# A change to a kernel

A Trainium2 kernel in Tile. Each change is traced through the code before it is run; then its result is given, and at the end why.

## The inputs

From the reference program:

~~~python
D_MODEL = 1024
BATCH = 1
SEQ = 256
DEPTH = 1
HEAD_DIM = 64
SB_HEADS = 8
SB_WIDTH = SB_HEADS * HEAD_DIM
RWKV_HEADS = 8
RWKV_WIDTH = RWKV_HEADS * HEAD_DIM
DECAY_RANK = 64
ICLR_RANK = 64
GATE_RANK = 128
RWKV_COLS = 3 * RWKV_WIDTH + DECAY_RANK + ICLR_RANK + GATE_RANK
IN_COLS = 3 * SB_WIDTH + RWKV_COLS + 2 * D_MODEL
PLE_DIM = 256
N_EXPERTS = 32
TOP_K = 4
EXPERT_HIDDEN = D_MODEL
SWIGLU_LIMIT = 7.0
SWIGLU_ALPHA = 1.702
Q_BLOCK = 128
MOE_BLOCK = 256
RMS_EPS = 1e-5
GN_EPS = 64e-5
kernel_name = "hybrid_stickbreak_rwkv7_moe_block"
_drawn_inputs = setup_inputs
def setup_inputs(seed: int = 0) -> dict:
    key = jax.random.key(seed)
    ks = jax.random.split(key, 32)
    L, D, E, F = DEPTH, D_MODEL, N_EXPERTS, EXPERT_HIDDEN
    nrm = lambda k, shape, s: jax.random.normal(k, shape, jnp.float32) * s
    return {
        "x": nrm(ks[0], (BATCH, SEQ, D), 1.0),
        "p": nrm(ks[1], (L, BATCH, SEQ, PLE_DIM), 1.0),
        "mix_norm_g": 1.0 + nrm(ks[2], (L, D), 0.02),
        "w_in": nrm(ks[3], (L, D, IN_COLS), D ** -0.5),
        "rwkv_mu": jax.random.uniform(ks[4], (L, RWKV_COLS), jnp.float32),
        "rwkv_w0": jax.random.uniform(ks[5], (L, RWKV_WIDTH), jnp.float32, -4.0, 1.0),
        "rwkv_w_up": nrm(ks[6], (L, DECAY_RANK, RWKV_WIDTH), 0.5 * DECAY_RANK ** -0.5),
        "rwkv_a0": nrm(ks[7], (L, RWKV_WIDTH), 0.1),
        "rwkv_a_up": nrm(ks[8], (L, ICLR_RANK, RWKV_WIDTH), ICLR_RANK ** -0.5),
        "rwkv_g_up": nrm(ks[9], (L, GATE_RANK, RWKV_WIDTH), GATE_RANK ** -0.5),
        "rwkv_k_k": 0.85 + nrm(ks[10], (L, RWKV_WIDTH), 0.05),
        "rwkv_k_a": 1.0 + nrm(ks[11], (L, RWKV_WIDTH), 0.05),
        "rwkv_r_k": nrm(ks[12], (L, RWKV_HEADS, HEAD_DIM), 0.1),
        "rwkv_lnx_w": 1.0 + nrm(ks[13], (L, RWKV_WIDTH), 0.02),
        "rwkv_lnx_b": nrm(ks[14], (L, RWKV_WIDTH), 0.01),
        "w_out_a": nrm(ks[15], (L, SB_WIDTH, D), SB_WIDTH ** -0.5),
        "w_out_b": nrm(ks[16], (L, RWKV_WIDTH, D), RWKV_WIDTH ** -0.5),
        "w_out": nrm(ks[17], (L, D, D), D ** -0.5),
        "ffn_norm_g": 1.0 + nrm(ks[18], (L, D), 0.02),
        "router_w": nrm(ks[19], (L, D, E), D ** -0.5),
        "router_b": nrm(ks[20], (L, E), 0.01),
        "exp_w1": nrm(ks[21], (L, E, D, 2 * F), D ** -0.5),
        "exp_b1": nrm(ks[22], (L, E, 2 * F), 0.01),
        "exp_w2": nrm(ks[23], (L, E, F, D), F ** -0.5),
        "exp_b2": nrm(ks[24], (L, E, D), 0.01),
        "ple_norm_g": 1.0 + nrm(ks[25], (L, D), 0.02),
        "ple_gate_w": nrm(ks[26], (L, D, D), D ** -0.5),
        "ple_proj_w": nrm(ks[27], (L, PLE_DIM, D), PLE_DIM ** -0.5),
        "final_norm_g": 1.0 + nrm(ks[28], (D,), 0.02),
    }
def setup_inputs(seed=0):
    import zlib
    import numpy as np
    out = dict(_drawn_inputs(seed))
    spreads = {}
    factors = {'rwkv_lnx_w': 2.733,
     'rwkv_lnx_b': 8.764,
     'exp_b1': 8.0,
     'exp_b2': 8.0,
     'ple_norm_g': 47.72,
     'final_norm_g': 7.513}
    for name, (base, spread) in spreads.items():
        noise = np.random.default_rng([zlib.crc32(name.encode()), seed]).standard_normal(out[name].shape)
        drawn = base * np.exp(spread * noise) if base else spread * noise
        out[name] = __import__('jax').numpy.asarray(drawn.astype(out[name].dtype))
    for name, factor in factors.items():
        out[name] = (out[name] * factor).astype(out[name].dtype)
    return out
~~~

## The kernel

This version passes the check below. Parts that the changes do not touch are left out, as marked.

~~~python
import math
from contextlib import ExitStack
import concourse.bass as bass
import concourse.tile as tile
from concourse import mybir
from concourse.bass import ds
from concourse._compat import with_exitstack
F32 = mybir.dt.float32
F32R = mybir.dt.float32r
I32 = mybir.dt.int32
U32 = mybir.dt.uint32
AF = mybir.ActivationFunctionType
OP = mybir.AluOpType
AX = mybir.AxisListType
PSUM = bass.MemoryType.PSUM
P = 128
D = 1024
KT = 8
S = 256
TB = 2
NE = 32
TOPK = 4
CAP = 64
SBW = 512
GN_EPS = 64e-5
RMS_EPS = 1e-5
# ... lines 27 to 34 stand in the diff
ORDER = """
S12 D12 M12.0 M12.1 M12.2 M12.3 pc S8 S9 C0 M8.0 M8.1 C1 D8
M8.2 M8.3 L12.0 D9 L12.1 L8.1 W0 M9.0 M9.1 S6 L8.0 M9.2 D6 W1
W1e M9.3 L9.0 M6.0 L9.1 M6.1 W0e M6.2 S7 D7 A1 M6.3 sc1 A0
sc0 A1e L6.0 kn A0e S10 kp0 G0 kne G1 kp1 sc2 G0e D10
# ... lines 40 to 57 left out
R1 cu3 D17 U1 M17.2 ce2 ce3 M17.3 F1 av2 ae2 av3 ae3 S19
V1 Gp1 qk5 qk4 Gp2 qe4 qe5 sp4 sp5 Y1 E17 M18.0 gn1 D19
M19.0 gn0 D18 ch4 M19.1 M19.2 M19.3 cu4 ch5 M18.1 M18.2 S20 GAR cu5
ce4 ce5 M18.3 E18 gv av4 ae4 av5 ae5 qk6 qk7 M20.0 qe6 sp6
ch6 cu6 qe7 D20 M20.1 M20.2 sp7 gT Sa1 M20.3 Gp3 ch7 gw Sa0
# ... lines 63 to 70 stand in the diff
@with_exitstack
def tile_decoder_block(
    ctx: ExitStack,
    tc: tile.TileContext,
# ... lines 75 to 79 left out
):
    nc = tc.nc
    V, A, G, PE = nc.vector, nc.scalar, nc.gpsimd, nc.tensor
# ... lines 83 to 86 left out
    cst = ctx.enter_context(tc.tile_pool(name="cst", bufs=1))
    stream = ctx.enter_context(tc.tile_pool(name="stream", bufs=2))
    small = ctx.enter_context(tc.tile_pool(name="small", bufs=2))
# ... lines 90 to 92 left out
    def act(dst, src, fn, **kw):
        if fn in (AF.Exp, AF.Ln):
            if tables[0] != "ln exp":
                A.preload_act_table_set("natural_log_exp_and_others")
            tables[0] = "ln exp"
        elif fn in (AF.Sigmoid, AF.Tanh):
            tables[0] = None
        A.activation(dst, src, fn, **kw)
    def mm(o, l, r, start, stop):
        PE.matmul(o, l, r, start=start, stop=stop)
# ... lines 103 to 109 left out
    tiles, holder, banks, slabs = {}, {}, {}, {}
# ... lines 111 to 127 left out
            t = (pool or ap_).tile(shape, dtype, tag=tag, name=name.replace(".", "_"), bufs=bufs)
        h = holder.setdefault(tag, [])
        h.append(name)
        tiles[name] = (t, h, bufs)
        return t
    def T(name):
        t, h, bufs = tiles[name]
        assert name in h[-bufs:], "stale " + name
        return t
    x_sb = new("x_sb", "AR", [P, TB, D], pool=slot_p)
    xv = x.rearrange("(tb q) d -> q tb d", q=P)
    for tb in range(TB):
# ... lines 140 to 143 left out
    G.iota(d0, pattern=[[1, P]], base=0, channel_multiplier=-1,
           allow_small_or_imprecise_dtypes=True)
    ident = cst.tile([P, P], F32, name="ident")
    V.tensor_scalar(ident, d0, 0.0, None, op0=OP.is_equal)
# ... lines 148 to 154 left out
    w2v = exp_w2[0].rearrange("e (kk q i) c -> e q kk i c", kk=4, i=2)
    w2z = exp_w2[0, NX - 1].rearrange("(h a q i) c -> q h a i c", h=2, a=2, i=2)
# ... lines 157 to 159 left out
    keys = [u[1:] for u in order if u[0] == "S"]
    seq = [("o", 0, n, 0) for n in range(4)]
    for e in range(NX):
        w1p = [("w1", e, 0, k) for k in range(KT)]
# ... lines 164 to 173 stand in the diff
        if isinstance(k, str):
            if k[0] in "ab":
                return (wav if k[0] == "a" else wbv)[:, :, int(k[1]) * 512:(int(k[1]) + 1) * 512]
            return w_in_v[:, :, int(k) * 256:(int(k) + 1) * 256]
# ... lines 178 to 180 left out
        if k == "pw":
# ... lines 182 to 184 left out
        if k == "w2":
            if e == NX - 1:
# ... lines 187 to 189 left out
    slots = {"st": [], "wh": [], "wl": []}
    parts, nload = {}, [0]
    def add_slots(kind, pool, *names):
        slots[kind] += [(pool, n) for n in names]
    def slot_tile(kind, dtype):
        sl = slots[kind].pop(0)
        return sl[0].tile([P, 2048], dtype, tag=sl[1], name=sl[1], bufs=1), sl
    def pump():
        while slots["st"] and nload[0] < len(keys):
            k = keys[nload[0]]
            nload[0] += 1
            st, sl = slot_tile("st", F32)
            if k[0] == "po":
                parts[k] = {"st": (st, sl)}
                continue
            src = source(k)
            if len(src.shape) == 4:
                dst = st.rearrange("q (h i c) -> q h i c", h=2, i=2)
                for h in range(2):
                    nc.sync.dma_start(dst[:, h], src[:, h])
            else:
                nc.sync.dma_start(st.rearrange("q (a b) -> q a b", b=src.shape[2]), src)
            parts[k] = {"st": (st, sl), "b": src.shape[2]}
# ... lines 213 to 215 left out
        d["wh"] = slot_tile("wh", F32R)
# ... lines 217 to 220 left out
        d["wl"] = slot_tile("wl", F32R)
        (eng or V).tensor_tensor(d["wl"][0], d["st"][0], d["wh"][0].bitcast(F32), op=OP.subtract)
# ... lines 223 to 247 left out
        V.tensor_scalar(ms, ss, scale, eps, op0=OP.mult, op1=OP.add)
# ... lines 249 to 268 left out
    def z_tok(k, ps):
        for part in range(4):
# ... lines 271 to 273 left out
            ts_ = slice(tb * P, (tb + 1) * P)
# ... lines 275 to 283 left out
    def newb(name, tag):
        return new(name, tag, [P, 512], pool=pps, bufs={"z": 2, "r": 2, "t": 4}[tag])
# ... lines 286 to 290 left out
    def q3(ps):
        return ps.rearrange("q (a b) -> q a b", b=P)
    units, done = {}, set()
    def unit(name, needs=""):
        def reg(fn):
            units[name] = (fn, needs.split())
            return fn
        return reg
# ... lines 299 to 307 left out
    row = [0]
# ... lines 309 to 340 left out
    for tb in range(TB):
# ... lines 342 to 348 left out
    for k2 in range(4):
        for kt in (2 * k2, 2 * k2 + 1):
            act(hTH[:, kt, :], ps_n[k2][:, (kt % 2) * 256:(kt % 2 + 1) * 256], AF.Copy,
                         scale=pc0[:, kt:kt + 1])
# ... lines 353 to 358 left out
    def _():
        ps = newb("pcT", "r")
        PE.transpose(ps[:, 0:NROW], prow, ident[0:NROW, 0:NROW])
        V.tensor_copy(pc, ps[:, 0:NROW])
        V.tensor_scalar(omu, col("mu", 0, 14), -1.0, 1.0, op0=OP.mult, op1=OP.add)
        V.tensor_scalar(oka, col("ka", 0, 4), -1.0, 1.0, op0=OP.mult, op1=OP.add)
# ... lines 365 to 371 left out
    def half(t, c):
# ... lines 373 to 390 left out
        act(dst, pv, AF.Copy, scale=omu[:, m + i:m + i + 1])
        V.scalar_tensor_tensor(dst[:, 1:S], pv[:, 0:S - 1], col("mu", m + i), dst[:, 1:S],
                               op0=OP.mult, op1=OP.add)
    onesr = cst.tile([P, P], F32R, name="onesr")
# ... lines 395 to 400 left out
    def _():
        V.tensor_scalar(onesr, d0, 0.0, 1.0, op0=OP.mult, op1=OP.add)
        rowi = new("rowi", "e3", [P, P], I32)
        G.iota(rowi, pattern=[[0, P]], base=0, channel_multiplier=1)
        coli = new("coli", "e4", [P, P], I32)
        G.iota(coli, pattern=[[1, P]], base=0, channel_multiplier=0)
        V.tensor_tensor(rowi, rowi, coli, op=OP.bitwise_xor)
        V.tensor_copy(new("xg", "at0", [P, P]), rowi)
        V.tensor_scalar(blk, T("xg"), 64.0, None, op0=OP.is_lt)
    @unit("C1")
    def _():
        hcol = new("hcol", "e5", [64, 512])
        for i in range(2):
            G.iota(hcol[32 * i:32 * i + 32, :], pattern=[[1, 512]], base=0, channel_multiplier=-64,
                   allow_small_or_imprecise_dtypes=True)
        V.tensor_scalar(hsel, hcol, 0.0, None, op0=OP.is_ge)
        V.scalar_tensor_tensor(hsel, hcol, 64.0, hsel.bitcast(F32), op0=OP.is_lt, op1=OP.mult)
    @unit("C2")
    def _():
        for i in range(2):
            V.tensor_scalar(mask2[:, i, :], d0, 0.0, None, op0=(OP.is_gt if i == 0 else OP.is_ge))
    @unit("C3", "C0")
    def _():
        ltm = new("ltm", "qkv0", [P, P], bufs=2)
        V.tensor_scalar(lvl[:, 0, :], T("xg"), 2.0, None, op0=OP.is_lt)
        V.tensor_scalar(ltm, d0, 0.0, None, op0=OP.is_lt)
        V.tensor_tensor(T("xg"), T("xg"), ltm, op=OP.mult)
    @unit("C4", "C3")
    def _():
        for l in range(1, 7):
            V.tensor_scalar(lvl[:, l, :], T("xg"), float(2 ** l), None, op0=OP.is_ge)
    @unit("C5", "C4")
    def _():
        V.tensor_tensor(lvl[:, 1:6, :], lvl[:, 1:6, :], lvl[:, 2:7, :], op=OP.subtract)
    @unit("C6", "C5")
    def _():
        V.tensor_tensor(lvl[:, 1:7, :], lvl[:, 1:7, :], ident.unsqueeze(1).to_broadcast([P, 6, P]), op=OP.add)
    @unit("C7")
    def _():
        V.tensor_scalar(tri_ge, d0, 0.0, None, op0=OP.is_le)
    lo = new("lo", "e8", [P, 2, S])
    @unit("L12.0", "M12.3 pc")
    def _():
        lerp("z12", lo[:, 0, :], 12, 0)
        act(lo[0:64, 0, :], lo[0:64, 0, :], AF.Tanh)
    @unit("L12.1", "M12.3 pc")
    def _():
        lerp("z12", lo[:, 1, :], 12, 1)
        act(lo[:, 1, :], lo[:, 1, :], AF.Sigmoid)
# ... lines 450 to 465 left out
    def lora(which, c):
# ... lines 467 to 470 left out
        ps = newb(f"lora{which}{c}", "r")
        l_ = T("lo")
        for i in range(2):
            j = 2 * c + i
            o = ps[:, i * 256:(i + 1) * 256]
            cs = slice(j * P, (j + 1) * P)
# ... lines 477 to 483 left out
        ps = T(f"lora{which}{c}")
# ... lines 485 to 505 left out
    def mid_exp(c):
        if "Lm" not in tiles:
            e4("Lm", "e8")
        Lm, Ls, sg = half(T("Lm"), c), half(T("Ls"), c), half(T("sg"), c)
        V.tensor_tensor(blocks(Lm), blocks(Ls), blocks(Ls)[:, :, 63:64].to_broadcast([P, 4, P]), op=OP.subtract)
        V.tensor_tensor(sg, Lm, sg, op=OP.subtract)
# ... lines 512 to 516 left out
    def _():
        V.tensor_tensor(svx, T("Lm")[:, :, P - 1], T("Ls")[:, :, P + 63], op=OP.add)
# ... lines 519 to 521 left out
        act(half(T(name), c), half(T(src), c), AF.Exp, scale=scale)
# ... lines 523 to 527 left out
    def _():
        act(sv, svx, AF.Exp, scale=-CDEC)
    @unit("kn", "C0 L8.0 L8.1 L9.0 L9.1")
    def _():
        ps = newb("kn", "r")
        for tb in range(TB):
            for j in range(4):
                mm(ps[:, tb * 8 + 2 * j:tb * 8 + 2 * j + 2], T("kk2")[:, j, tb * P:(tb + 1) * P],
                   blk[:, 0:P:64], True, True)
    @unit("kne", "kn")
    def _():
        ssk = new("ssk", "hs", [P, 16], pool=small)
        V.tensor_scalar(ssk, T("kn")[:, 0:16], 1e-24, None, op0=OP.max)
        G.tensor_tensor(ssk, ssk, nhalf, op=OP.pow)
# ... lines 542 to 546 left out
        for tb in range(TB):
# ... lines 548 to 557 left out
    def _():
        tiles["kT"] = heads_T(T("ssk"), "kTp", "tH")
# ... lines 560 to 574 left out
        (G if ENG.get(eng, "V") == "G" else V).tensor_tensor(o, a, b, op=OP.mult)
# ... lines 576 to 596 left out
    def gram(tb, h):
# ... lines 598 to 601 left out
        cs = slice(tb * P, (tb + 1) * P)
        ps = newb(f"gm{tb}{h}p", "t")
# ... lines 604 to 611 left out
    for tb in range(TB):
# ... lines 613 to 618 left out
        ps = newb(f"vt{tb}", "t")
# ... lines 620 to 624 left out
        ps = newb(f"bk{i}", "t")
# ... lines 626 to 628 left out
    for tb in range(TB):
# ... lines 630 to 638 left out
        ps = newb(f"bo{c}", "t")
# ... lines 640 to 669 left out
        ps = newb(f"lx{l}{tb}{hf}", "t")
# ... lines 671 to 675 left out
    def lev_t(l, tb, hf):
# ... lines 677 to 683 left out
        X = T(f"X{tb}")[:, hs, :]
# ... lines 685 to 697 left out
        for tb in range(TB):
# ... lines 699 to 708 left out
        ps = newb(f"R{tb}", "t")
# ... lines 710 to 720 left out
        ps = newb(f"U{tb}", "t")
# ... lines 722 to 726 left out
        ps = newb(f"F{tb}", "t")
# ... lines 728 to 734 left out
        ps = newb(f"V{tb}", "t")
# ... lines 736 to 739 left out
    def _():
        S1 = new("S1", "lvl", [P, 4, P])
        ps = newb("S1p", "t")
        for j in range(4):
            js = slice(j * P, (j + 1) * P)
            mm(ps[:, js], T("bktok")[:, 0, js], T("su")[:, 0, js], True, False)
            mm(ps[:, js], T("bktok")[:, 1, js], T("vtok")[:, 0, js], False, True)
        for j in range(4):
            V.scalar_tensor_tensor(S1[:, j, :], ps[:, j * P:(j + 1) * P], sv[:, j:j + 1], blk,
                                   op0=OP.mult, op1=OP.mult)
# ... lines 750 to 752 left out
        ps = newb(f"Y{tb}", "t")
# ... lines 754 to 763 left out
    for tb in range(TB):
# ... lines 765 to 773 left out
        ps = newb(f"gn{c}", "t")
# ... lines 775 to 779 left out
    def _():
        ps = newb("gv", "t")
        for tb in range(TB):
            for j in range(4):
                mm(ps[:, tb * 8 + 2 * j:tb * 8 + 2 * j + 2], T("sq")[:, j, tb * P:(tb + 1) * P],
                   blk[:, 0:P:64], True, True)
        vv = new("vv", "hs", [P, 16], pool=small)
        V.tensor_scalar(vv, ps[:, 0:16], 1.0 / 64, GN_EPS, op0=OP.mult, op1=OP.add)
        G.tensor_tensor(vv, vv, nhalf, op=OP.pow)
    @unit("gw", "gn0 gn1 gl0 gl1")
    def _():
        V.tensor_tensor(T("yc"), T("yc"), T("g"), op=OP.mult)
    @unit("gT", "gv kT")
    def _():
        tiles["gT"] = heads_T(T("vv"), "gTp", "mask2")
# ... lines 795 to 826 left out
        G.affine_select(d, d, pattern=[[0, 2], [1, P]], compare_op=OP.is_gt, fill=0.0, base=0, channel_multiplier=-1)
# ... lines 828 to 836 left out
        ps = att_bank(f"qk{h}", "r")
# ... lines 838 to 840 left out
        ps = T(f"qk{h}")
# ... lines 842 to 845 left out
        act(t, t, AF.Exp, scale=-1.0)
        act(t, t, AF.Ln, bias=1.0)
        V.scalar_tensor_tensor(t, z, 0.0, t, op0=OP.max, op1=OP.add)
# ... lines 849 to 853 left out
        (G if ENG.get(f"al{h}", "V") == "G" else V).tensor_tensor(tL, t, tH.bitcast(F32), op=OP.subtract)
    def att_cum(h):
        tH, tL = T(f"tH{h}"), T(f"tL{h}")
        ps = att_bank(f"cu{h}", "r")
# ... lines 858 to 870 left out
        ps = att_bank(f"av{h}", "r")
# ... lines 872 to 879 left out
        ps = T(f"av{h}")
# ... lines 881 to 889 left out
    def out_mm(w, c2, ps, yH, yL):
        wh, wl = w
        for i in range(2):
            o = ps[:, i * 256:(i + 1) * 256]
            cs = slice((2 * c2 + i) * P, (2 * c2 + i + 1) * P)
# ... lines 895 to 921 left out
        (G if ENG.get(f"me{c}", "G") == "G" else V).tensor_tensor(ga, ga, gb, op=OP.add)
# ... lines 923 to 933 left out
    sec = {}
    def more_slots(tag):
        add_slots("st", slot_p, tag)
        pump()
# ... lines 938 to 941 left out
    for tag, needs in (("p0", "lt610 lt611"), ("p1", "V0 lx610 lx611"), ("p2", "V1"), ("p3", "Y1"), ("AR", "Y1")):
        units["G" + tag] = ((lambda tag=tag: more_slots(tag)), needs.split())
    @unit("X", "oa0 oa1 oa2 oa3 go0 go1 M20.3 M19.3 M18.3 M17.3 M16.3 M15.3 M14.3 M13.3 M5.3 M4.3")
    def _():
        apool_cm.close()
        apB_cm.close()
        ex = sec["ex"] = ctx.enter_context(tc.tile_pool(name="ex", bufs=1, reuse_waits="tile"))
        st2 = ctx.enter_context(tc.tile_pool(name="st2", bufs=1, reuse_waits="tile"))
        add_slots("wh", st2, "wh2")
        acc = sec["acc"] = ex.tile([P, TB, D], F32, name="acc")
        for tb in range(TB):
            nc.sync.dma_start(acc[:, tb, :], xv[:, tb, :])
        y0, y1 = (ex.tile([P, 2, D], F32, tag=f"y{i}", name="xy") for i in range(2))
        gB = sec["gB"] = y0[:, 1, :]
        nc.sync.dma_start(gB, ffn_norm_g[0:1, :].partition_broadcast(P))
        rb = sec["rb"] = ex.tile([P, NE], F32, name="rb")
        nc.sync.dma_start(rb, router_b[0:1, :].partition_broadcast(P))
        rw = sec["rw"] = ex.tile([P, KT, NE], F32, tag="rw", name="rw")
        nc.sync.dma_start(rw, router_w[0].rearrange("(kt q) e -> q kt e", q=P))
# ... lines 961 to 969 stand in the diff
        sec["xg"] = [y0[:, 0, :], y1[:, 0, :]]
# ... lines 971 to 984 stand in the diff
        V.tensor_scalar(sec["triur"], d1, 0.0, None, op0=OP.is_gt)
    @unit("rw", "X")
# ... lines 987 to 1005 stand in the diff
        ps = T(f"zw{c}")
        w = w_part(seq[c], part)
        for tb in range(TB):
            o = ps[:, tb * 256:(tb + 1) * 256]
            ts_ = slice(tb * P, (tb + 1) * P)
            for kt in range(KT):
                lH, lL = mH[kt // 2][:, kt % 2, ts_], mL[kt // 2][:, kt % 2, ts_]
# ... lines 1013 to 1015 left out
                else:
                    mm(o, lH, w[:, kt, :], False, tb == 1 and kt == KT - 1)
        if part == 1:
            used(seq[c])
            if c == 3:
                slots["st"] += slots["wh"] + slots["wl"]
                pump()
    def wout_add(c):
        cs = slice(c * 256, (c + 1) * 256)
        V.tensor_tensor(sec["acc"][:, :, cs], sec["acc"][:, :, cs], T(f"zw{c}").rearrange("q (a b) -> q a b", b=256),
                        op=OP.add)
    def wout_sq(c):
        cs = slice(c * 256, (c + 1) * 256)
        for tb in range(TB):
            sqj = sec["ex"].tile([P, 256], F32, tag="oh", name="sqj")
            act(sqj, sec["acc"][:, tb, cs], AF.Square, accum_out=sec["ss4"][:, tb, c:c + 1])
    def wout_xg(c):
        cs = slice(c * 256, (c + 1) * 256)
        for tb in range(TB):
            G.tensor_tensor(sec["xg"][tb][:, cs], sec["acc"][:, tb, cs], sec["gB"][:, cs], op=OP.mult)
    def wout_T(c):
        ps = newb(f"xT{c}", "t")
        for i in range(2):
            for tb in range(TB):
                PE.transpose(ps[:, i * 256 + tb * P:i * 256 + (tb + 1) * P],
                             sec["acc"][:, tb, (2 * c + i) * P:(2 * c + i + 1) * P], ident)
    def logits(c):
        if c == 0:
            for tb in range(TB):
                newb(f"lg{tb}", "r")
        for kt in (2 * c, 2 * c + 1):
            for tb in range(TB):
                mm(T(f"lg{tb}")[:, 0:NE], sec["xT"][:, kt, tb * P:(tb + 1) * P], sec["rw"][:, kt, :], kt == 0, kt == KT - 1)
    for c in range(4):
        for tb in range(TB):
            units[f"w{c}{tb}"] = ((lambda c=c, tb=tb: wout(c, tb)), ([f"q{c}", f"w{c}0"] if tb else [f"Q{c}", "X"]) + [f"ml{i}" for i in range(4)])
# ... lines 1052 to 1055 left out
        units[f"wu{c}"] = ((lambda c=c: copy(f"wu{c}", flat(sec["xT"][:, 2 * c:2 * c + 2, :]), T(f"xT{c}"))), [f"wt{c}"])
        units[f"lg{c}"] = ((lambda c=c: logits(c)), [f"wu{c}", f"lg{c - 1}" if c else "rw"])
    for n in range(4):
        units[f"Q{n}"] = ((lambda n=n: high(seq[n])), [f"Q{n - 1}" if n else "X"])
        units[f"q{n}"] = ((lambda n=n: low(seq[n])), [f"Q{n}"] + ([f"q{n - 1}"] if n else []))
    def emit(order):
        for name in order:
            fn, needs = units[name]
            for n in needs:
                assert n in done, (name, n)
            assert name not in done, name
            fn()
            done.add(name)
# ... lines 1069 to 1080 stand in the diff
    pro.close()
    eb = ctx.enter_context(tc.tile_pool(name="eb", bufs=1, side="right", reuse_waits="tile"))
    add_slots("st", eb, "st10")
    pump()
    hf = eb.tile([P, TB, D], F32, tag="hf", name="hf")
    rt = ex.tile([P, 4, TB, NE], F32, tag="rw", name="rt")
    lg, slot, Wg, wov_g = (rt[:, i] for i in range(4))
    mx = ex.tile([P, TB, 8], F32, name="mx")
    ix = ex.tile([P, TB, 8], U32, name="ix")
    for tb in range(TB):
        V.scalar_tensor_tensor(lg[:, tb, :], lgp[tb][:, 0:NE], rs[:, tb:tb + 1], rb, op0=OP.mult, op1=OP.add)
    for tb in range(TB):
# ... lines 1093 to 1099 stand in the diff
        V.max_index(ix[:, tb, :], mx[:, tb, :], lg[:, tb, :])
    gt = ex.tile([P, TB, TOPK], F32, name="gt")
    V.tensor_tensor(gt, mx[:, :, 0:TOPK], mx[:, :, 0:1].to_broadcast([P, TB, TOPK]), op=OP.subtract)
    act(gt, gt, AF.Exp)
    ixf = ex.tile([P, TB, TOPK], F32, name="ixf")
    V.tensor_copy(ixf, ix[:, :, 0:TOPK])
    oh = ex.tile([P, TB * TOPK, NE], F32, tag="oh", name="oh")
    V.tensor_tensor(oh, iota32.unsqueeze(1).to_broadcast([P, TB * TOPK, NE]),
                    ixf.rearrange("q b k -> q (b k)").unsqueeze(2).to_broadcast([P, TB * TOPK, NE]),
                    op=OP.is_equal)
    mask = ex.tile([P, TB, NE], F32R, name="mask")
    V.tensor_reduce(mask, oh.rearrange("q (b k) e -> q b e k", k=TOPK), axis=AX.X, op=OP.max)
    warm(bank("z", 2), WARM[0])
    rkp = bank("t", 4)
    mm(rkp[:, 0:NE], sec["triur"], mask[:, 0, :], True, True)
    mm(rkp[:, NE:2 * NE], sec["triur"], mask[:, 1, :], True, False)
    mm(rkp[:, NE:2 * NE], onesr, mask[:, 0, :], False, True)
    rkc = bank("t", 4)
    mm(rkc[:, 0:NE], onesr, mask[:, 0, :], True, False)
    mm(rkc[:, 0:NE], onesr, mask[:, 1, :], False, True)
    V.scalar_tensor_tensor(slot, rkp[:, 0:2 * NE].rearrange("q (b e) -> q b e", e=NE), 1.0, mask.bitcast(F32),
                           op0=OP.add, op1=OP.mult)
    cnt = small.tile([P, 1], F32, tag="cnt", name="cnt")
    V.tensor_reduce(cnt, rkc[:, 0:NE], axis=AX.X, op=OP.max)
    warm(bank("z", 2), WARM[1])
    pps_cm.close()
# ... lines 1126 to 1146 stand in the diff
    def gather_T(e):
        ps = xs_t[e] = xbank("m")
        for c in range(4):
            PE.transpose(ps[:, c * P:(c + 1) * P], xs_t[e, "s"][:, c * P:(c + 1) * P], ident)
    def gather_out(e):
        xp_t[e] = eb.tile([P, KT, CAP], F32, tag="xp", name="xp", bufs=2)
        act(xp_t[e].rearrange("q (n c) s -> q n c s", n=2), xs_t.pop(e).rearrange("q (c n s) -> q n c s", c=4, n=2),
            AF.Copy)
# ... lines 1155 to 1179 stand in the diff
        for c in range(2):
            ps = ps_t.pop(("gu", e, c)).rearrange("q (f two) -> q two f", two=2)
            o = gu_t[e][:, :, c * 256:(c + 1) * 256]
            if c == 0:
                act(o, ps, AF.Copy)
            else:
                V.tensor_copy(o, ps)
    def tr(e):
        gt_t[e] = (xbank("gT"), xbank("uT"))
        for g in range(2):
            for a in range(2):
                for i in range(2):
                    u = 2 * a + i
                    PE.transpose(gt_t[e][g][:, u * P:(u + 1) * P], gu_t[e][:, g, 256 * a + i:256 * a + 256:2], ident)
# ... lines 1194 to 1202 stand in the diff
    def m2(e, kk):
        if kk == 0:
            ps_t["y", e] = xbank("y")
        h, a = divmod(kk, 2)
        w = parts["w2", e, 0, kk]["st"][0]
        for i in range(2):
            for n, o in enumerate(halves_of(ps_t["y", e])):
                mm(o, hp_t[e][:, 2 * a + i, h, :], w[:, i * D + n * 512:i * D + (n + 1) * 512],
                   kk + i == 0, kk == 3 and i == 1)
        used(("w2", e, 0, kk))
    def m2_out(e, n=None):
        yH, yL = (eb.tile([P, 512], F32R, tag=f"y{t}", name="y" + t) for t in "HL")
        y_t[e, n] = yH, yL
        ps = ps_t.pop(("y", e, n) if n is not None else ("y", e))
        act(yH, ps, AF.Copy, scale=gte_t[e])
        V.scalar_tensor_tensor(yL, ps, gte_t[e], yH.bitcast(F32), op0=OP.mult, op1=OP.subtract)
    def add_to(tb, n, ps):
        cs = slice(n * 512, (n + 1) * 512)
        V.tensor_tensor(acc[:, tb, cs], acc[:, tb, cs], ps, op=OP.add)
    def scatter(e, tb):
        ps = [xbank(f"sc{n}") for n in range(2)]
        for i in range(2):
            for n in range(2):
                r = slice(64 * n, 64 * n + 64)
                mm(ps[n], pt_t[e][r, tb * P:(tb + 1) * P], y_t[e, None][i][r, :], i == 0, i == 1)
        for n in range(2):
            add_to(tb, n, ps[n])
    onehots(0)
    gather(0)
    gather_mid(0)
# ... lines 1233 to 1243 stand in the diff
        V.reciprocal(gsum, gsum)
        V.tensor_tensor(gt, gt, gsum.unsqueeze(2).to_broadcast([P, TB, TOPK]), op=OP.mult)
# ... lines 1246 to 1259 stand in the diff
        for tb in range(TB):
            PE.transpose(ps[0:NE, tb * P:(tb + 1) * P], Wg[:, tb, :], ident)
        b2_t["g"] = b2w[:, D:D + S]
        V.tensor_copy(b2_t["g"], ps[0:NE, 0:S])
    def b2(tb):
        for n in range(2):
# ... lines 1266 to 1274 stand in the diff
            V.tensor_copy(wcol, wov_g[:, :, ds(ei, 1)].rearrange("q b o -> q (b o)"))
            with tc.For_i(0, D, P) as hu:
                gu = eb.tile([P, TB, 256], F32, tag="sg", name="ogu")
                for tb in range(TB):
                    nc.sync.dma_start(gu[:, tb, :], exp_b1[0, ds(ei, 1), ds(hu * 2, 256)].partition_broadcast(P))
                with tc.For_i(0, D, P) as r:
                    st = eb.tile([P, 1, 256], F32, tag="us", name="ow")
                    nc.sync.dma_start(st, exp_w1[0, ds(ei, 1), ds(r, P), ds(hu * 2, 256)].rearrange("o q f -> q o f"))
                    for tb in range(TB):
                        hx = eb.tile([P, P], F32, tag="ox", name="hx")
                        V.tensor_copy(hx, hf[:, tb, ds(r, P)])
                        ps = xbank("m")
                        PE.transpose(ps[:, 0:P], hx, ident)
                        hxT = eb.tile([P, P], F32, tag="ox", name="hxT")
                        V.tensor_copy(hxT, ps[:, 0:P])
                        mm(ps[:, 256:512], hxT, st[:, 0, :], True, True)
                        V.tensor_tensor(gu[:, tb, :], gu[:, tb, :], ps[:, 256:512], op=OP.add)
                hT = eb.tile([P, S], F32, tag="yL", name="hT")
                ps = xbank("m")
                for tb in range(TB):
                    g2 = gu[:, tb, :].rearrange("q (f two) -> q two f", two=2)
                    gs = eb.tile([P, 512], F32, tag="yH", name="ogs")
                    V.tensor_scalar(gs[:, 0:P], g2[:, 0, :], 7.0, None, op0=OP.min)
                    act(gs[:, P:2 * P], gs[:, 0:P], AF.Sigmoid, scale=1.702)
                    V.tensor_tensor(gs[:, 0:P], gs[:, 0:P], gs[:, P:2 * P], op=OP.mult)
                    V.tensor_scalar(gs[:, P:2 * P], g2[:, 1, :], 7.0, -7.0, op0=OP.min, op1=OP.max)
                    V.scalar_tensor_tensor(gs[:, 0:P], gs[:, P:2 * P], 1.0, gs[:, 0:P], op0=OP.add, op1=OP.mult)
                    PE.transpose(ps[:, tb * P:(tb + 1) * P], gs[:, 0:P], ident)
                V.tensor_copy(hT, ps[:, 0:S])
                for m in range(2):
                    cm = slice(m * 512, (m + 1) * 512)
                    st = eb.tile([P, 1, 512], F32, tag="us", name="ow2")
# ... lines 1307 to 1313 left out
    fin = {}
# ... lines 1315 to 1319 left out
        ps = xbank("m")
# ... lines 1321 to 1327 left out
        n, tb = divmod(u, 2)
# ... lines 1329 to 1331 left out
        ps = xbank(f"sc{u % 2}")
# ... lines 1333 to 1337 left out
    def squares(k, n, tb):
        cs = slice(n * 512, (n + 1) * 512)
        sq = eb.tile([P, 2, 512], F32, tag="gu", name="sq")
        act(sq[:, 0, :], acc[:, tb, cs], AF.Square, accum_out=fin[k][:, tb, n:n + 1])
    def rstd2(k, tb):
        r = fin["r" + k, tb] = small.tile([P, 1], F32, tag="r2" + k, name="r2", bufs=2)
        V.tensor_tensor(r, fin[k][:, tb, 0:1], fin[k][:, tb, 1:2], op=OP.add)
        V.tensor_scalar(r, r, 1.0 / D, RMS_EPS, op0=OP.mult, op1=OP.add)
        G.tensor_tensor(r, r, nhalf[:, 0:1], op=OP.pow)
    def x2_T(j, tag):
        ps = fin["T", j] = xbank(tag)
        for i in range(2):
            for tb in range(TB):
                kt = 2 * j + i
                PE.transpose(ps[:, i * 256 + tb * P:i * 256 + (tb + 1) * P], acc[:, tb, kt * P:(kt + 1) * P], ident)
    def x2_out(j):
        if j % 2 == 0:
            fin["HL", j // 2] = spare([P, 2, 4, S], F32R)
        H, L = (fin["HL", j // 2][:, i] for i in range(2))
        for i in range(2):
            k = 2 * (j % 2) + i
            pv = fin["T", j][:, i * 256:(i + 1) * 256]
            g = gcols[:, 2 * j + i:2 * j + i + 1]
            act(H[:, k, :], pv, AF.Copy, scale=g)
            V.scalar_tensor_tensor(L[:, k, :], pv, g, H[:, k, :].bitcast(F32), op0=OP.mult, op1=OP.subtract)
    def pg_hi(j):
        wh = fin["w", j, 0] = spare([P, 2, D], F32R)
        act(flat(wh), parts["pg", 0, 0, j]["st"][0], AF.Copy)
    def pg_lo(j):
        wl = fin["w", j, 1] = spare([P, 2, D], F32R)
# ... lines 1368 to 1385 stand in the diff
            fin["sg", n, tb] = eb.tile([P, 512], F32, tag=("gs", "sg", "yH", "yL")[2 * tb + n], name="psg")
            act(fin["sg", n, tb], fin["pg", n, tb], AF.Sigmoid, scale=fin["rs1", tb])
        else:
            sg_ = fin["sg", n, tb]
            V.tensor_tensor(sg_, sg_, ple_t["out"][:, tb, cs], op=OP.mult)
            V.tensor_tensor(acc[:, tb, cs], acc[:, tb, cs], sg_, op=OP.add)
    def fb_load():
        fin["fB"] = spare([P, D], F32)
        nc.sync.dma_start(fin["fB"], final_norm_g.unsqueeze(0).partition_broadcast(P))
    ov = out.rearrange("(tb q) d -> q tb d", q=P)
    def final(tb, n):
        cs = slice(n * 512, (n + 1) * 512)
        V.scalar_tensor_tensor(acc[:, tb, cs], acc[:, tb, cs], fin["rs2", tb], fin["fB"][:, cs], op0=OP.mult, op1=OP.mult)
        (A if n == 0 else nc.sync).dma_start(ov[:, tb, cs], acc[:, tb, cs])
    Z = NX - 1
    fin["s1"] = small.tile([P, TB, 2], F32, tag="s1", name="s1", bufs=1)
    fin["s2"] = small.tile([P, TB, 2], F32, tag="s2", name="s2", bufs=1)
    b2_at = {B2_AT: b2_load, B2_AT + 1: lambda: b2(0), B2_AT + 2: lambda: b2(1)}
# ... lines 1404 to 1414 stand in the diff
        if e == PLE_AT - 1:
            ple_load()
        if e == PLE_AT:
            ple_T()
        if e in (PLE_AT + 1, PLE_AT + 2):
            for u in range(2):
                ple(2 * (e - PLE_AT - 1) + u)
# ... lines 1422 to 1433 stand in the diff
        if e == 1:
            gather_T(2)
# ... lines 1436 to 1445 stand in the diff
            with tc.If(over > CAP):
                overflow()
        nxt = e + 2 if e else 1
        if nxt < NX:
# ... lines 1450 to 1452 left out
        if nxt < NX:
            gather_T(nxt)
        m1(e, 7)
        m1_out(e)
        if nxt < NX:
            gather_out(nxt)
# ... lines 1459 to 1465 stand in the diff
            w = parts["w2", Z, n, a]["st"][0].rearrange("q (h i c) -> q h i c", h=2, i=2)
            for i in range(2):
                for h, o in enumerate(halves_of(ps)):
                    mm(o, hp_t[Z][:, 2 * a + i, h, :], w[:, h, i, :], a + i == 0, a + i == 2)
            used(("w2", Z, n, a))
    def last_scatter(n):
        for tb in range(TB):
            ps = xbank(f"sc{tb}")
            for i in range(2):
# ... lines 1475 to 1504 stand in the diff
    pg_lo(2)
    pg_hi(3)
    pg_lo(3)
    for n in range(2):
        for tb in range(TB):
            squares("s1", n, tb)
# ... lines 1511 to 1517 stand in the diff
        pg_out(n, tb, 0)
        if k:
            pg_out(*GROUPS[k - 1], 1)
            squares("s2", *GROUPS[k - 1])
# ... lines 1522 to 1557 left out
~~~

## The check

Each version is built for the chip and then run in the instruction-level simulator with its race detector on. The run must end, and the outputs must be finite and agree with the reference within bounds. A version can fail by a data race, a semaphore race, a deadlock, NaN or inf, wrong values, a read of memory that it has not written, or a refusal by the build. The simulator fills memory that was never written with NaN and refuses most reads of bytes that still belong to an earlier tile. Tile gives a tile its slot at its first write; tiles of one tag take their slots in the order in which the code first writes them, while other ready work may be reordered; a deadlock over slots is found when the kernel is built. The race detector takes semaphore waits and drains, with what follows from them, as order. Queue order serves between TensorE's matmuls and transposes, except in the row-tile case below; on another engine it does not order a compute instruction's write after an earlier compute instruction's read, whatever the distance. It also counts as data races, when nothing orders them, two engines on one PSUM bank and 32-partition quadrant, reads included; two matmuls from different row tiles of one tiling mode into one bank and quadrant; and two Pool instructions in which different Q7 cores both read or both write the same 16 partitions, the cores being counted from each operand's start partition. A wait on an engine's compute instruction covers its earlier compute instructions. Most reads of SBUF or PSUM bytes last written under another tensor's name are refused, padding included.

## Change 1, to the kernel above

~~~diff
--- before.py
+++ after.py
@@ -27,8 +27,8 @@
 CDEC = math.exp(-0.5)
 NREF = 1
 NX = NE
-WARM = (12, 4, 12, 4)
-OVF_AT = 8
+WARM = (4, 1, 2, 3)
+OVF_AT = 3
 B2_AT = 9
 PLE_AT = 27
 ENG = {'Bb0': 'G', 'T500': 'A', 'TT100': 'V', 'Kt0': 'G', 'E5': 'V', 'T511': 'V', 'Bb1': 'G', 'TT510': 'V', 'km1': 'G', 'km0': 'G', 'vt': 'A', 'E0': 'A', 'T301': 'V', 'TT110': 'V', 'T611': 'V', 'E4': 'V', 'TT401': 'V', 'TT311': 'A', 'Ba1': 'V', 'TT201': 'A', 'E1': 'A', 'T311': 'V', 'T310': 'V', 'T211': 'V', 'T501': 'A', 'T400': 'V', 'T200': 'V', 'Ba0': 'G', 'Kt1': 'G', 'T610': 'A', 'T100': 'V', 'T201': 'A', 'TT310': 'V', 'TT500': 'A', 'TT601': 'A', 'T601': 'V', 'TT411': 'A', 'T210': 'A', 'T101': 'A', 'ARb1': 'G', 'T410': 'V', 'T110': 'A', 'TT610': 'A', 'TT611': 'A', 'TT211': 'V', 'T510': 'V', 'TT501': 'A', 'TT200': 'A', 'TT111': 'A', 'bk': 'A', 'TT410': 'A', 'TT600': 'A', 'T600': 'V', 'TT400': 'A', 'TT301': 'V', 'E2': 'V', 'E3': 'A', 'TT101': 'A', 'TT511': 'A', 'TT300': 'V', 'T300': 'A', 'TT210': 'V', 'T111': 'V', 'T401': 'V', 'T411': 'A', 'Dm200': 'V', 'Dpg00': 'G', 'Dp200': 'V', 'Dm111': 'V', 'Dp211': 'V', 'Dpg10': 'V', 'Dm121': 'V', 'Dm210': 'V', 'Dpg11': 'G', 'Dm110': 'G', 'Dm131': 'V', 'Dpg01': 'G', 'Dp201': 'G', 'Dm130': 'V', 'Xm00': 'V', 'Xm11': 'G', 'al20': 'V', 'al01': 'V', 'al30': 'G', 'al21': 'V', 'al11': 'V', 'al00': 'G', 'al31': 'G', 'al10': 'V', 'TT000': 'A', 'Xm10': 'G', 'TT011': 'V', 'TT010': 'V', 'Xm01': 'G', 'T010': 'V', 'T001': 'V', 'T000': 'V', 'ARb0': 'G', 'Bcu7': 'G'}
@@ -63,8 +63,8 @@
 Da1 ce6 cu7 ce7 E19 gb1 Da0 av6 ae6 av7 ae7 go1 E20 oa0
 gb0 oae0 oa1 go0 Sb0 oa3 oae1 oa2 oae3 Db0 Sb1 X Q0 ob1
 me1 oae2 mh1 Db1 ob0 me0 Q1 q0 ob3 me3 mh0 mh3 ml0 ob2
-me2 mh2 ml1 ml2 ml3 w00 w01 we0 rw q1 w10 w11 b1H C8
-b1L wt0 Q2 we1 w20 Q3 q2 q3 wu0 wx0 w21 w30 we2
+me2 mh2 ml1 ml2 ml3 w00 w01 we0 rw q1 w10 w11 C8 b1T
+b1e wt0 Q2 we1 w20 Q3 q2 q3 wu0 wx0 w21 w30 we2
 w31 we3 wx1 wt1 wx2 wt2 wt3 ws0 ws1 ws2 wu2 wu1
 lg0 lg1 lg2 wu3 lg3 ws3 wx3
 """
@@ -164,10 +164,9 @@
         w2p = [("w2", e - 1, 0, kk) for kk in range(4)] if e else []
         if e == PLE_AT:
             seq += [("pw", 0, 0, 0), ("po", 0, 0, 0)]
-        seq += w1p[:3] + w2p + w1p[3:]
-    seq += [("pg", 0, 0, 0), ("pg", 0, 0, 1)]
-    seq += [("w2", NX - 1, 0, a) for a in range(2)]
-    seq += [("w2", NX - 1, 1, a) for a in range(2)]
+        seq += w1p[:3] + w2p + w1p[3:] if e < NX - 1 else w1p + w2p
+    for n in range(2):
+        seq += [("w2", NX - 1, n, 0), ("w2", NX - 1, n, 1), ("pg", 0, 0, n)]
     seq += [("pg", 0, 0, 2), ("pg", 0, 0, 3)]
     keys += seq
     def source(k):
@@ -961,9 +960,7 @@
         sec["b1f"] = y1[:, 1, :]
         for i in range(2):
             nc.sync.dma_start(sec["b1f"][64 * i:64 * i + 32, :], exp_b1[0][:, i * D:(i + 1) * D])
-        sec["b1s"] = ex.tile([P, D], F32R, name="b1s")
-        sec["ohb"] = ex.tile([P, NE], F32, name="ohb")
-        sec["half"] = ex.tile([P, P], F32, name="half")
+        sec["b1c"] = ex.tile([P, 2, 8, NE], F32, name="b1c")
         add_slots("st", st2, "st2", "st3", "st4")
         pump()
         sec["xT"] = ex.tile([P, KT, S], F32, tag="xT", name="xT")
@@ -971,14 +968,13 @@
         sec["ss4"] = small.tile([P, TB, 4], F32, tag="ss4", name="ss4", bufs=1)
     @unit("C8", "X")
     def _():
-        iota64, iota32, i2 = (sec["ex"].tile(sh, F32, name=n) for n, sh in
-                              (("iota64", [P, 2, CAP]), ("iota32", [P, NE]), ("i2", [P, CAP])))
-        sec.update(iota64=iota64, iota32=iota32, i2=i2)
+        iota64, iota32 = (sec["ex"].tile(sh, F32, name=n) for n, sh in
+                          (("iota64", [P, 2, CAP]), ("iota32", [P, NE])))
+        sec.update(iota64=iota64, iota32=iota32)
         G.iota(iota64, pattern=[[0, 2], [1, CAP]], base=1, channel_multiplier=0,
                allow_small_or_imprecise_dtypes=True)
         G.iota(iota32, pattern=[[1, NE]], base=0, channel_multiplier=0,
                allow_small_or_imprecise_dtypes=True)
-        V.tensor_tensor(i2, ident[:, 0:64], ident[:, 64:128], op=OP.add)
         d1 = sec["ex"].tile([P, P], F32, tag="oh", name="d1")
         G.iota(d1, pattern=[[1, P]], base=0, channel_multiplier=-1, allow_small_or_imprecise_dtypes=True)
         sec["triur"] = sec["ex"].tile([P, P], F32R, tag="triur", name="triur")
@@ -987,19 +983,19 @@
     def _():
         rw = sec["rw"]
         V.tensor_tensor(rw, rw, col("ffn", 0, 8).unsqueeze(2).to_broadcast([P, KT, NE]), op=OP.mult)
-    @unit("b1H", "X")
-    def _():
-        for i in (0, 64):
-            act(sec["b1s"][i:i + 32, :], sec["b1f"][i:i + 32, :], AF.Copy)
-    @unit("b1L", "b1H C8")
-    def _():
-        b1s, i2, ohb = sec["b1s"], sec["i2"], sec["ohb"]
-        for i in (0, 64):
-            V.tensor_tensor(b1s[i + 32:i + 64, :], sec["b1f"][i:i + 32, :], b1s[i:i + 32, :].bitcast(F32), op=OP.subtract)
-        V.tensor_tensor(ohb, i2[:, 0:32], i2[:, 32:64], op=OP.add)
-        V.memset(sec["half"], 0.0)
-        for i in (0, 64):
-            V.memset(sec["half"][i:i + 64, i:i + 64], 1.0)
+    @unit("b1T", "X")
+    def _():
+        for h in range(2):
+            ps, r = newb(f"b1p{h}", "t"), slice(64 * h, 64 * h + NE)
+            for g in range(2):
+                for u in range(4):
+                    c, o = 512 * (u // 2) + 2 * (u % 2) + g, (g * 4 + u) * NE
+                    PE.transpose(ps[:, o:o + NE], sec["b1f"][r, c:c + 509:4], ident[r, r])
+    @unit("b1e", "b1T")
+    def _():
+        for h in range(2):
+            act(sec["b1c"].rearrange("q g (u h) e -> q h (g u) e", h=2)[:, h],
+                T(f"b1p{h}")[:, 0:8 * NE].rearrange("q (u e) -> q u e", e=NE), AF.Copy)
     def wout(c, part):
         if part == 0:
             newb(f"zw{c}", "z")
@@ -1069,12 +1065,12 @@
         assert len(done) == len(units), set(units) - done
     done.add("S" + keys[0])
     emit(order[1:])
-    ex, acc, xg, rb, ss4, b1s, ohb, halfm, iota64, iota32 = (
-        sec[n] for n in ("ex", "acc", "xg", "rb", "ss4", "b1s", "ohb", "half", "iota64", "iota32"))
+    ex, acc, xg, rb, ss4, b1c, iota64, iota32 = (
+        sec[n] for n in ("ex", "acc", "xg", "rb", "ss4", "b1c", "iota64", "iota32"))
     lgp = [T(f"lg{tb}") for tb in range(TB)]
     def warm(ps, n):
         for _ in range(n):
-            mm(ps, onesr, b1s[:, 0:512], True, True)
+            mm(ps, ident, acc[:, 0, 0:512], True, True)
     ss = small.tile([P, TB], F32, tag="nss", name="ss2")
     V.tensor_reduce(ss, ss4, axis=AX.X, op=OP.add)
     rs = rstd_of(ss, TB, 1.0 / D, RMS_EPS, "n")
@@ -1093,7 +1089,7 @@
         V.max(mx[:, tb, :], lg[:, tb, :])
     for tb in range(TB):
         act(hf[:, tb, :], xg[tb], AF.Copy, scale=rs[:, tb:tb + 1])
-    for tag in ("y0", "y1"):
+    for tag in ("y0", "y1", "xT"):
         add_slots("st", ex, tag)
     pump()
     for tb in range(TB):
@@ -1126,21 +1122,24 @@
     xps = ctx.enter_context(tc.tile_pool(name="xps", bufs=1, space=PSUM, reuse_waits="tile"))
     def xbank(tag, bufs=1):
         return xps.tile([P, 512], F32, tag=tag, name=tag, bufs=bufs)
-    xp_t, xs_t, pp_t, pt_t, gu_t, gt_t, hp_t, y_t, ps_t, p_t, gte_t, bo_t = ({} for _ in range(12))
+    xp_t, xs_t, pp_t, pt_t, gu_t, gt_t, hp_t, y_t, ps_t, p_t, gte_t, pw_t = ({} for _ in range(12))
     i64 = iota64.rearrange("q a b -> q (a b)")
     def onehots(e):
-        p_t[e] = eb.tile([P, TB, P], F32R, tag="p2", name="p2", bufs=2)
+        p_t[e] = eb.tile([P, TB, P], F32, tag="p2", name="p2", bufs=2)
         for tb in range(TB):
             (G if e > 1 else V).tensor_scalar(p_t[e][:, tb, :], i64, slot[:, tb, e:e + 1], None, op0=OP.is_equal)
-        bo_t[e] = eb.tile([P, P], F32R, tag="bo", name="bo", bufs=2)
-        G.tensor_scalar(bo_t[e], halfm, ohb[:, e:e + 1], None, op0=OP.mult)
+    def weigh(e):
+        pw_t[e] = eb.tile([P, TB, P], F32, tag="pw", name="pw")
+        for tb in range(TB):
+            G.tensor_scalar(pw_t[e][:, tb, :], i64, slot[:, tb, e:e + 1], Wg[:, tb, e:e + 1],
+                            op0=OP.is_equal, op1=OP.mult)
     def halves_of(ps):
         return ps[0:64, :], ps[64:128, :]
     def gather(e):
         ps = xs_t[e] = xbank("m")
         for tb in range(TB):
             for n, o in enumerate(halves_of(ps)):
-                mm(o, p_t[e][:, tb, 0:CAP].bitcast(F32), hf[:, tb, n * 512:(n + 1) * 512], tb == 0, tb == 1)
+                mm(o, p_t[e][:, tb, 0:CAP], hf[:, tb, n * 512:(n + 1) * 512], tb == 0, tb == 1)
     def gather_mid(e):
         xs_t[e, "s"] = eb.tile([P, 512], F32, tag="sg", name="xs")
         act(xs_t[e, "s"], xs_t.pop(e), AF.Copy)
@@ -1155,25 +1154,21 @@
     def scat_T(e):
         ps = pp_t[e] = xbank("m")
         for tb in range(TB):
-            mm(ps[:, tb * P:(tb + 1) * P], p_t[e][:, tb, :], identr2, True, True)
-        for i, w in enumerate((WgH, WgL)):
-            for tb in range(TB):
-                mm(ps[:, S:S + 2], p_t[e][:, tb, :], w[:, tb, e - e % 2:e - e % 2 + 2], i + tb == 0, i + tb == 2)
+            PE.transpose(ps[:, tb * P:(tb + 1) * P], pw_t[e][:, tb, :], ident)
     def scat_out(e):
-        pt_t[e] = eb.tile([P, S], F32R, tag="pt", name="pt", bufs=3)
-        act(pt_t[e], pp_t[e][:, 0:S], AF.Copy)
+        ps = pp_t.pop(e)[:, 0:S]
+        pt_t[e] = eb.tile([P, S], F32R, tag="pt", name="pt", bufs=2)
+        V.tensor_scalar(pt_t[e], ps, 0.0, None, op0=OP.is_gt)
         gte_t[e] = small.tile([P, 1], F32, tag="gte", name="gte", bufs=4)
-        V.tensor_copy(gte_t[e], pp_t.pop(e)[:, S + e % 2:S + e % 2 + 1])
-    def b1_mm(e):
-        for c in range(2):
-            ps = ps_t["gu", e, c] = xbank(f"gu{c}")
-            mm(ps, bo_t[e], b1s[:, c * 512:(c + 1) * 512], True, False)
+        V.tensor_reduce(gte_t[e], ps, axis=AX.X, op=OP.add)
     def m1(e, k):
         w = parts["w1", e, 0, k]["st"][0]
         for c in range(2):
+            if k == 0:
+                ps_t["gu", e, c] = xbank(f"gu{c}")
             for h, o in enumerate(halves_of(ps_t["gu", e, c])):
                 n = 2 * h + c
-                mm(o, xp_t[e][:, k, :], w[:, n * 512:(n + 1) * 512], False, k == KT - 1)
+                mm(o, xp_t[e][:, k, :], w[:, n * 512:(n + 1) * 512], k == 0, k == KT - 1)
         used(("w1", e, 0, k))
     def m1_out(e):
         gu_t[e] = eb.tile([P, 2, 512], F32, tag="gu", name="gu")
@@ -1194,9 +1189,14 @@
     def swiglu(e):
         gp, up = gt_t.pop(e)
         gs, us, sg = (eb.tile([P, 512], F32, tag=n, name=n) for n in ("gs", "us", "sg"))
-        V.tensor_scalar(gs, gp, 7.0, None, op0=OP.min)
-        act(sg, gs, AF.Sigmoid, scale=1.702)
-        V.tensor_scalar(us, up, 7.0, -7.0, op0=OP.min, op1=OP.max)
+        for g, (o, ps) in enumerate(((gs, gp), (us, up))):
+            V.tensor_tensor(o.rearrange("q (u s) -> q u s", s=CAP), ps.rearrange("q (u s) -> q u s", s=CAP),
+                            b1c[:, g, :, e:e + 1].to_broadcast([P, 8, CAP]), op=OP.add)
+            if g == 0:
+                V.tensor_scalar(gs, gs, 7.0, None, op0=OP.min)
+                act(sg, gs, AF.Sigmoid, scale=1.702)
+            else:
+                V.tensor_scalar(us, us, 7.0, -7.0, op0=OP.min, op1=OP.max)
         V.tensor_tensor(gs, gs, sg, op=OP.mult)
         V.scalar_tensor_tensor(us, us, 1.0, gs, op0=OP.add, op1=OP.mult)
         hp_t[e] = us.rearrange("q (u h s) -> q u h s", u=4, h=2)
@@ -1233,11 +1233,7 @@
     gather_T(0)
     gather_out(0)
     onehots(1)
-    b1_mm(0)
     gsum = small.tile([P, TB], F32, tag="gsum", name="gsum")
-    WgH = ex.tile([P, TB, NE], F32R, name="WgH")
-    WgL = ex.tile([P, TB, NE], F32R, name="WgL")
-    identr2 = ex.tile([P, P], F32R, tag="triur", name="identr2")
     cnti = small.tile([P, 1], I32, tag="cnti", name="cnti")
     def slot_gates():
         V.tensor_reduce(gsum, gt, axis=AX.X, op=OP.add)
@@ -1246,14 +1242,11 @@
         V.tensor_tensor(oh, oh, gt.rearrange("q b k -> q (b k)").unsqueeze(2).to_broadcast([P, TB * TOPK, NE]),
                         op=OP.mult)
         V.tensor_reduce(Wg, oh.rearrange("q (b k) e -> q b e k", k=TOPK), axis=AX.X, op=OP.add)
-        V.tensor_copy(WgH, Wg)
-        V.tensor_tensor(WgL, Wg, WgH.bitcast(F32), op=OP.subtract)
-        V.tensor_copy(identr2, ident)
         V.tensor_copy(cnti, cnt)
         V.scalar_tensor_tensor(wov_g, slot, float(CAP), Wg, op0=OP.is_gt, op1=OP.mult)
     b2_t = {}
     def b2_load():
-        b2w = ex.tile([NE, D + S], F32, tag="xT", name="b2s")
+        b2w = ex.tile([NE, D + S], F32, name="b2s")
         b2_t["b2"] = b2w[:, 0:D]
         G.dma_start(b2_t["b2"], exp_b2[0])
         ps = xbank("sc0")
@@ -1266,9 +1259,6 @@
             ps = xbank(f"sc{n}")
             mm(ps, b2_t["g"][:, tb * P:(tb + 1) * P], b2_t["b2"][:, n * 512:(n + 1) * 512], True, True)
             add_to(tb, n, ps)
-        if tb == 1:
-            add_slots("st", ex, "xT")
-            pump()
     def overflow():
         with tc.For_i(0, NE, 1) as ei:
             wcol = small.tile([P, TB], F32, tag="wcol", name="wcol", bufs=1)
@@ -1368,18 +1358,20 @@
         d = parts["pg", 0, 0, j]
         V.tensor_tensor(flat(wl), d["st"][0], flat(fin["w", j, 0]).bitcast(F32), op=OP.subtract)
         slots["st"].append(d["st"][1])
-    def pg(j, n, tb):
-        wh, wl = (fin["w", j, i] for i in range(2))
-        if j == 0:
+    def pg(j, n, tb, which=(0, 1)):
+        wh, wl = (fin["w", j, i] if i in which else None for i in range(2))
+        if j == 0 and 0 in which:
             fin["pg", n, tb] = xbank((("gu0", "gu1"), ("uT", "y"))[tb][n])
         ps = fin["pg", n, tb]
         H, L = (fin["HL", j // 2][:, i] for i in range(2))
         cs, ts_ = slice(n * 512, (n + 1) * 512), slice(tb * P, (tb + 1) * P)
         for i in range(2):
             k = 2 * (j % 2) + i
-            mm(ps, H[:, k, ts_], wh[:, i, cs], j + i == 0, False)
-            mm(ps, L[:, k, ts_], wh[:, i, cs], False, False)
-            mm(ps, H[:, k, ts_], wl[:, i, cs], False, j == 3 and i == 1)
+            if 0 in which:
+                mm(ps, H[:, k, ts_], wh[:, i, cs], j + i == 0, False)
+                mm(ps, L[:, k, ts_], wh[:, i, cs], False, False)
+            if 1 in which:
+                mm(ps, H[:, k, ts_], wl[:, i, cs], False, j == 3 and i == 1)
     def pg_out(n, tb, i):
         cs = slice(n * 512, (n + 1) * 512)
         if i == 0:
@@ -1404,11 +1396,11 @@
     for e in range(NX):
         if e:
             tr(e - 1)
-            b1_mm(e)
             swiglu(e - 1)
         m1(e, 0)
         if e == 0:
             slot_gates()
+            weigh(0)
         m1(e, 1)
         if e in b2_at:
             b2_at[e]()
@@ -1422,12 +1414,14 @@
         m1(e, 2)
         scat_T(e)
         scat_out(e)
+        if e + 1 < NX:
+            weigh(e + 1)
         if e + 2 < NX:
             onehots(e + 2)
         if e == 1:
             gather(2)
             gather_mid(2)
-        if e:
+        if e and e < Z:
             for kk in range(4):
                 m2(e - 1, kk)
             m2_out(e - 1)
@@ -1436,10 +1430,10 @@
             gather_out(2)
         m1(e, 3)
         m1(e, 4)
-        if e:
+        if e and e < Z:
             scatter(e - 1, 0)
         m1(e, 5)
-        if e:
+        if e and e < Z:
             scatter(e - 1, 1)
         if e == OVF_AT:
             over = nc.values_load(cnti[0:1, 0:1], min_val=0, max_val=S)
@@ -1459,7 +1453,7 @@
     def fill(n, tag="m"):
         ps = xbank(tag)
         for _ in range(n):
-            mm(ps, identr2, b1s[:, 0:512], True, True)
+            mm(ps, ident, hf[:, 0, 0:512], True, True)
     def last(n):
         ps = ps_t["y", Z, n] = xbank(("y", "m")[n])
         for a in range(2):
@@ -1475,30 +1469,38 @@
                 mm(ps, pt_t[Z][:, tb * P:(tb + 1) * P], y_t[Z, n][i], i == 0, i == 1)
             add_to(tb, n, ps)
     GROUPS = [(n, tb) for tb in range(TB) for n in range(2)]
+    m2(Z - 1, 0)
     tr(Z)
     swiglu(Z)
-    for j in range(2):
-        pg_hi(j)
-        pg_lo(j)
-    fill(WARM[2])
+    for kk in range(1, 4):
+        m2(Z - 1, kk)
+    m2_out(Z - 1)
+    for tb in range(TB):
+        scatter(Z - 1, tb)
     last(0)
     m2_out(Z, 0)
-    fill(WARM[3])
+    pg_hi(0)
+    fill(WARM[2])
     last_scatter(0)
-    fill(WARM[3])
     for j in range(2):
         x2_T(j, ("gT", "sc0")[j])
     for j in range(2):
         x2_out(j)
+    pg_lo(0)
+    fill(WARM[3])
     last(1)
     m2_out(Z, 1)
-    pg(0, *GROUPS[0])
-    pg(0, *GROUPS[1])
+    for g in GROUPS:
+        pg(0, *g, (0,))
     last_scatter(1)
-    pg(0, *GROUPS[2])
-    pg(0, *GROUPS[3])
+    for g in GROUPS:
+        pg(0, *g, (1,))
     for j in (2, 3):
         x2_T(j, ("gT", "m")[j % 2])
+    pg_hi(1)
+    pg_lo(1)
+    for g in GROUPS:
+        pg(1, *g)
     pg_hi(2)
     for j in (2, 3):
         x2_out(j)
@@ -1511,7 +1513,7 @@
     for tb in range(TB):
         rstd2("s1", tb)
     fb_load()
-    for j in range(1, 4):
+    for j in range(2, 4):
         for g in GROUPS:
             pg(j, *g)
     for k, (n, tb) in enumerate(GROUPS):
~~~

### Trace

1. Hunks in order.
 - `WARM` and `OVF_AT` change.
 - The order string swaps `b1H`/`b1L` for `b1T`/`b1e`.
 - The load order near expert 31 changes.
 - `b1s`, `ohb`, `half`, `i2` are dropped and `b1c` [P,2,8,32] is added.
 - The warm-up operands become `ident` and `acc`.
 - Tag `xT` joins the `st` slots early.
 - `p2` becomes F32, and `weigh`/`pw` is new.
 - `scat_T`/`scat_out` are rewritten, with `pt` going from 3 to 2 buffers.
 - `b1_mm` goes, so `m1` starts its own group and `swiglu` adds the bias.
 - `WgH`, `WgL`, `identr2` go, and `b2s` gets its own tile.
 - `pg` gains `which`.
 - Expert 30's second layer moves to a new tail.

2. Bias layout. Rows 0-31 and 64-95 of `b1f` hold columns 0-1023 and 1024-2047 of `exp_b1`. `b1T` takes `r = 64h..64h+31`, exactly the rows that the DMA wrote. For u=0, g=0: c=0, columns 0,4,...,508, 128 of them. For u=3, g=1: c=512+2+1=515, last column 1023, inside D. The output is [128,32] at o=(g*4+u)*32, last 224..255. The matching activations: `m1` puts column h*1024+c*512+j on half h. `m1_out` splits even and odd, and `tr` takes 256a+i+2q, which is column 512a+2i+g+4q. That equals the bias column with u=2a+i.

3. `b1e` view. In `b1c` the strides are g 256, u 64, h 32, e 1. Merging (g u) needs 4*64=256, which holds. In `swiglu` the bank's free index is u*128+h*64+s, so `(u s)` with s=64 gives eight groups ordered (u h), as in `b1c[:, g, :, e:e+1]`. Each add has one PSUM input and one SBUF input, within VectorE's limit. The values agree.

4. Could the two bias row tiles collide? h=0 runs on rows 0-31 into `b1p0`, h=1 on rows 64-95 into `b1p1`. These are two tiles of tag `t` with four buffers, hence different banks. The identity block `ident[r, r]` starts on the same partition as the data. `T(f"b1p{h}")` is taken before `wt0`, so the stale assertion holds. ScalarE reads each bank before its reuse.

5. `m1` start flags. k=0 writes partitions 0-63 and 64-127 of `gu0`, then of `gu1`, with start on each. The Trainium skill's PSUM page says the clear covers only the quadrants written, so the second half's start leaves the first alone. Each later k accumulates in its own quadrants. Nothing still expects `b1_mm`.

6. Gates. `weigh(0)` follows `slot_gates()`, which writes `Wg`. `weigh(e+1)` follows `scat_out(e)`, so `pw_t[31]` is made at e=30. The transpose gives, on slot row s, the gate at the one token in that slot and zero elsewhere. Is every gate positive? It is a normalised exponential of top-four logits, so yes, and `is_gt` 0 gives the one-hot. The row sum has one nonzero term and is the gate. Two F32 pointer scalars share a dtype, and GpSimd reads SBUF only. `pt` with two buffers: at e, `scat_out(e)` may replace e-2, whose scatter ended in trip e-1. At the tail, 30 and 31 are held.

7. Names removed. `fill` now reads `ident` and `hf`, `warm` reads `ident` and `acc`; all are F32 and written. In the printed lines `p_t` is read by `gather` alone. `b2s` columns 0-1023 come by DMA and 1024-1279 by the copy before `b2(0)`. `xT` enters the slot list after the logits, its last readers, so a load waits for them.

8. Load order. For e<31: w1 0-2, w2 of e-1, w1 3-7, as consumed. For 31: w1 0-7, then w2 of 30, matching `if e and e < Z`. The tail consumes w2(31,0,·), pg0, w2(31,1,·), pg1, pg2, pg3, the new key order. FIFO slots therefore do not strand a key. `spare` is left out; its call count is unchanged, and its first call now comes after more weights have been used.

9. Tail and tag `us`, one buffer. `m2(Z - 1, 0)` reads `hp_t[30]`, a view of `us`. Then `swiglu(Z)` makes a new `us`, and `m2(Z-1,1..3)` still read the old one. Is this a cycle? The new tile's first write waits for all readers of the old, the m2 matmuls with kk up to 3. Those need w2(30,kk), bank `y` and the old `us`. None needs anything made from `us(31)`. `tr(31)` before them on TensorE needs only `gu_t[31]` and the banks `gT`/`uT`, read by `swiglu(30)`. So the matmuls can be scheduled while the VectorE write is held. The overlap is shortened, but no cycle forms and no bytes are read stale.

10. Tail banks. `y`: expert 30, `last(0)`, then `fin["pg",1,1]`, each after its reader. `m`: `fill`, `fill`, `last(1)`, `x2_T(3)`. `sc0`: scatter, `last_scatter(0)`, `x2_T(1)`, `last_scatter(1)`, with `x2_out(1)` printed before the last. `gu0`, `gu1`, `uT` are free after `m1_out(31)` and `swiglu(31)`. `yH`/`yL` for 30 are read by its scatters before `m2_out(Z, 0)`. For j=0, `pg` with `(0,)` starts the groups, using `fin["w",0,0]` and `HL0`, and `(1,)` comes after `pg_lo(0)`. No group is started twice.

11. Does the residual still close per half? `x2_T(0)` and `x2_T(1)` read `acc` columns 0-511, complete once `scatter(30,·)` and `last_scatter(0)` have run. `x2_T(2)` and `x2_T(3)` follow `last_scatter(1)`. Both orders are data dependences.

12. Overflow at e=3 runs after `slot_gates`, `m2_out(2)` and both scatters of 2, with `us`, `sg`, `yH`, `yL` at the same stage as at 8. The banks `gu0`/`gu1` of expert 3 are not named in its printed lines.

13. Space. Added: 2048+1024+5120=8192 B. Removed: 4096+128+512+256+256+256+1024+1024=7552 B. Growth is 640 B per partition; the total cannot be formed from the printed lines.

14. Weighing. No fault was followed to a failure. The riskiest new access is the late read of `hp_t[30]` after `swiglu(Z)`, closed by `hp_t` holding the old `us` tile, whose release waits for `m2(Z-1,3)`, with nothing in `m2` depending on the new one. What remains open is the unseen space total and `spare`. The forecast is a pass, with a build refusal or slot deadlock as the residual risk.

Verdict before the run: it passes the check (chance of passing: 82 in 100).

### Result

The version passed the check. It also gave the right result on a Trainium2 chip.

## Why change 1 passed

A near version failed with a data race:

~~~text
PsumBankConflict: PSUM bank conflict (core 0): PE WRITE(b1p_2898) and the earlier PE WRITE(b1p_2898) both use PSUM bank 4, partitions 0-31, and nothing orders them: the earlier instruction is PE instruction #1801 and engine PE is only synchronized with PE instructions through #1752. PSUM collision: two Tensor Engine matmuls from different row tiles (stationary operands at SBUF partitions 0 and 64, tiling mode 32x128) write the same PSUM bank quadrant (partitions 0-127 and 0-127) without ordering. The PE array runs different row tiles of one tiling mode concurrently; on trn2 this is NRT error 1004 (PSUM_COLLISION) at 4 or more fp32 columns per matmul and silently wrong sums at 1-2 columns.
[cut]
~~~

From that version to this one:

~~~diff
--- before.py
+++ after.py
@@ -986,14 +986,15 @@
     @unit("b1T", "X")
     def _():
-        ps = newb("b1p", "t")
-        for g in range(2):
-            for u in range(4):
-                for h in range(2):
-                    c, o = 512 * (u // 2) + 2 * (u % 2) + g, ((g * 4 + u) * 2 + h) * NE
-                    r = slice(64 * h, 64 * h + NE)
+        for h in range(2):
+            ps, r = newb(f"b1p{h}", "t"), slice(64 * h, 64 * h + NE)
+            for g in range(2):
+                for u in range(4):
+                    c, o = 512 * (u // 2) + 2 * (u % 2) + g, (g * 4 + u) * NE
                     PE.transpose(ps[:, o:o + NE], sec["b1f"][r, c:c + 509:4], ident[r, r])
     @unit("b1e", "b1T")
     def _():
-        act(sec["b1c"].rearrange("q g u e -> q (g u e)"), T("b1p"), AF.Copy)
+        for h in range(2):
+            act(sec["b1c"].rearrange("q g (u h) e -> q h (g u) e", h=2)[:, h],
+                T(f"b1p{h}")[:, 0:8 * NE].rearrange("q (u e) -> q u e", e=NE), AF.Copy)
     def wout(c, part):
         if part == 0:
~~~

The easiest place to break is `b1T`. Its transposes read `b1f` at `r = slice(64 * h, 64 * h + NE)`, rows 0-31 and rows 64-95, so they run on two row tiles while each writes all 128 output partitions.

The near version put both into one `newb("b1p", "t")` bank with `h` innermost. The message reports two PE writes to `b1p` in bank 4, stationary partitions 0 and 64, tiling mode 32x128, with nothing ordering them. It does not say which `g`, `u` transposes met; likely a neighbouring `h` pair.

The deciding rule is in the message and in the Trainium skill's PSUM page: different row tiles of one tiling mode may not write one bank and quadrant at the same time, even at disjoint columns, and TensorE queue order does not separate them. Here `newb(f"b1p{h}", "t")` gives each row tile its own live tile of a four-buffer tag, hence its own bank. Within one bank all eight transposes share a row tile.

`b1e` evacuates each bank's 256 columns through `"q g (u h) e -> q h (g u) e"`, restoring the layout that `swiglu` indexes. The run confirms the values, and the chip run agrees.

The trace in hindsight. The forecast was right. Step 4 decided it: it asked whether the two bias row tiles collide and closed that with `b1p0` and `b1p1` as two tiles of tag `t`, in different banks. Steps 2 and 3 closed the column and stride mapping. Recounted: last column 515 + 508 = 1023, last output 224..255, space 8192 - 7552 = 640 B. Steps 8 and 13 left `spare` and the space total to unseen lines; the pass settles both, and also the slot-cycle question of step 9.

To carry over. When transposes or matmuls take operands from different start partitions with 32-row operands, check that each row tile writes its own PSUM bank; disjoint columns of one bank do not separate them.
